# A change to a kernel

A Trainium2 kernel in Tile. Each change is traced through the code before it is run; then its result is given, and at the end why.

## The inputs

From the reference program:

~~~python
D_MODEL = 1024
BATCH = 1
SEQ = 2048
DEPTH = 1
N_META = 16
MIX_WIDTH = D_MODEL
POOL_WIDTH = MIX_WIDTH // 2
POOL_WINDOWS = (2, 4, 8, 16)
N_POOL_GROUPS = 4
POOL_GROUP = POOL_WIDTH // N_POOL_GROUPS
GLA_HEADS = 4
GLA_VDIM = MIX_WIDTH - POOL_WIDTH
GLA_HEAD_V = GLA_VDIM // GLA_HEADS
GLA_KDIM = GLA_VDIM // 2
GLA_HEAD_K = GLA_KDIM // GLA_HEADS
GATE_RANK = 16
GATE_NORMALIZER = 16.0
CHUNK = 64
N_GROUPS = 4
EXPERTS_PER_GROUP = 4
N_EXPERTS = N_GROUPS * EXPERTS_PER_GROUP
TOP_K_IN_GROUP = 2
EXPERT_HIDDEN = D_MODEL // 4
EPS = 1e-6
IN_COLS = POOL_WIDTH + 2 * GLA_KDIM + 2 * GLA_VDIM + GATE_RANK
SPLIT_POINTS = (POOL_WIDTH,
                POOL_WIDTH + GLA_KDIM,
                POOL_WIDTH + 2 * GLA_KDIM,
                POOL_WIDTH + 2 * GLA_KDIM + GLA_VDIM,
                POOL_WIDTH + 2 * GLA_KDIM + 2 * GLA_VDIM)
kernel_name = "hymba_pool_gla_hmoe_block"
_drawn_inputs = setup_inputs
def setup_inputs(seed: int = 0) -> dict:
    key = jax.random.key(seed)
    ks = jax.random.split(key, 20)
    n = jax.random.normal
    D = D_MODEL
    return {
        "x": n(ks[0], (BATCH, SEQ, D), jnp.float32),
        "meta_tokens": n(ks[1], (N_META, D), jnp.float32),
        "norm_mix_w": 1.0 + 0.05 * n(ks[2], (DEPTH, D), jnp.float32),
        "w_in": n(ks[3], (DEPTH, D, IN_COLS), jnp.float32) * D ** -0.5,
        "w_gate_up": n(ks[4], (DEPTH, GATE_RANK, GLA_KDIM), jnp.float32) * GATE_RANK ** -0.5,
        "b_gate": 0.1 * n(ks[5], (DEPTH, GLA_KDIM), jnp.float32),
        "gla_norm_w": 1.0 + 0.05 * n(ks[6], (DEPTH, GLA_HEAD_V), jnp.float32),
        "pool_w": n(ks[7], (DEPTH, N_POOL_GROUPS, POOL_GROUP, POOL_GROUP), jnp.float32) * POOL_GROUP ** -0.5,
        "pool_scale": 1.0 + 0.05 * n(ks[8], (DEPTH, POOL_WIDTH), jnp.float32),
        "w_out": n(ks[9], (DEPTH, MIX_WIDTH, D), jnp.float32) * MIX_WIDTH ** -0.5,
        "norm_ffn_w": 1.0 + 0.05 * n(ks[10], (DEPTH, D), jnp.float32),
        "w_router_group": n(ks[11], (DEPTH, D, N_GROUPS), jnp.float32) * D ** -0.5,
        "b_router_group": 0.01 * n(ks[12], (DEPTH, N_GROUPS), jnp.float32),
        "w_router_expert": n(ks[13], (DEPTH, D, N_EXPERTS), jnp.float32) * D ** -0.5,
        "b_router_expert": 0.01 * n(ks[14], (DEPTH, N_EXPERTS), jnp.float32),
        "w_expert_gate": n(ks[15], (DEPTH, N_EXPERTS, D, EXPERT_HIDDEN), jnp.float32) * D ** -0.5,
        "w_expert_up": n(ks[16], (DEPTH, N_EXPERTS, D, EXPERT_HIDDEN), jnp.float32) * D ** -0.5,
        "w_expert_down": n(ks[17], (DEPTH, N_EXPERTS, EXPERT_HIDDEN, D), jnp.float32) * EXPERT_HIDDEN ** -0.5,
        "final_norm_w": 1.0 + 0.05 * n(ks[18], (D,), jnp.float32),
    }
def setup_inputs(seed=0):
    import zlib
    import numpy as np
    out = dict(_drawn_inputs(seed))
    spreads = {}
    factors = {'b_router_group': 4.605, 'b_router_expert': 8.0}
    for name, (base, spread) in spreads.items():
        noise = np.random.default_rng([zlib.crc32(name.encode()), seed]).standard_normal(out[name].shape)
        drawn = base * np.exp(spread * noise) if base else spread * noise
        out[name] = __import__('jax').numpy.asarray(drawn.astype(out[name].dtype))
    for name, factor in factors.items():
        out[name] = (out[name] * factor).astype(out[name].dtype)
    return out
~~~

## The kernel

This version passes the check below. Parts that the changes do not touch are left out, as marked.

~~~python
import numpy as np
from contextlib import ExitStack
import concourse.bass as bass
import concourse.bacc as _bacc
import concourse.tile as _tile
from concourse import mybir
F32 = mybir.dt.float32
F32R = mybir.dt.float32r
BF = mybir.dt.bfloat16
I32 = mybir.dt.int32
AF = mybir.ActivationFunctionType
OP = mybir.AluOpType
AX = mybir.AxisListType
PSUM = bass.MemoryType.PSUM
DRAM = bass.MemoryType.DRAM
NT = 16
D = 1024
KB = 8
NMETA = 16
NE = 16
EPS = 1e-6
SCALE = 2.0 ** 26
CAP = 320
MEDIUM = 288
SMALL = 256
MID = 5
LARGE = 10
EARLY = 13
FIRST = 2
OOB = 4096.0
GB, RB = 6, 6
WRB = 5
def newton_rstd(nc, pool, name, ms, n, p=128, out=None):
    y = pool.tile([128, n], F32, name=f"{name}_y")[:p]
    t = pool.tile([128, n], F32, name=f"{name}_t")[:p]
    r = pool.tile([128, n], F32, name=f"{name}_r")[:p] if out is None else out
    nc.scalar.activation(y, ms, AF.Ln)
    nc.scalar.activation(y, y, AF.Exp, scale=-0.5)
    if n == 1:
        nc.vector.scalar_tensor_tensor(t, y, y, ms, op0=OP.mult, op1=OP.mult)
# ... lines 41 to 46 left out
def seed_rstd(nc, pool, ms, n, p=128):
    V = nc.vector
    y = pool.tile([128, n], F32, name="sr_y", bufs=3)[:p]
    t = pool.tile([128, n], F32, name="sr_t", bufs=3)[:p]
# ... lines 51 to 61 left out
def body(ctx, tc, I, O):
    nc = tc.nc
    V = nc.vector
    out = O["out"]
    per = ctx.enter_context(tc.tile_pool(name="per", bufs=1))
    dram = ctx.enter_context(tc.tile_pool(name="dram", bufs=1, space=DRAM))
    psum = ctx.enter_context(tc.tile_pool(name="psum", bufs=1, space=PSUM))
    raw = ctx.enter_context(tc.tile_pool(name="raw", bufs=3))
    c1 = ctx.enter_context(ExitStack())
    st = c1.enter_context(tc.tile_pool(name="st", bufs=1))
    we = c1.enter_context(tc.tile_pool(name="we", bufs=2))
    sl = c1.enter_context(tc.tile_pool(name="sl", bufs=1))
    wk = c1.enter_context(tc.tile_pool(name="wk", bufs=2))
    def bank(tag, shape=(128, 512)):
        return psum.tile(list(shape), F32, name=tag, bufs=2 if tag == "mm" else 1)
    def must_follow(ins, earlier):
        for o_ in earlier:
            tc.add_manual_dep(ins.ins, o_.ins.name,
                              mybir.DependencyInfo(mybir.DependencyClass.Sync, mybir.DependencyReason.DATA),
                              reason="rows written through indices")
    def queued_after(ins, earlier):
        tc.add_manual_dep(ins.ins, earlier.ins.name,
                          mybir.DependencyInfo(mybir.DependencyClass.NoSync, mybir.DependencyReason.DATA),
                          reason="order in the queue")
    def load_raw(src):
        r = raw.tile([128, 1024], F32, name="raw")
        nc.sync.dma_start(r, src)
        return r
    def split_scaled(hi, lo, src, s):
        return (nc.scalar.activation(hi, src, AF.Copy, scale=s),
                V.scalar_tensor_tensor(lo, src, s, hi.bitcast(F32), op0=OP.mult, op1=OP.subtract))
    def split(hi, lo, src, eng=None):
        return (nc.scalar.activation(hi, src, AF.Copy),
                (eng or V).tensor_tensor(lo, src, hi.bitcast(F32), op=OP.subtract))
    WP = [[per.tile([128, 1024], F32R, name=f"ws{k}{h}") for h in range(2)] for k in range(KB // 2)]
    WS = [[WP[k // 2][h][:, (k % 2) * 512:(k % 2) * 512 + 512] for h in range(2)] for k in range(KB)]
    WB = [[per.tile([128, 1060], F32R, name=f"wb{k}{h}") for h in range(2)] for k in range(KB)]
    nc.scalar.preload_act_table_set("natural_log_exp_and_others")
    X, R = {}, {}
    def load_x(t):
        xt = we.tile([128, KB, 128], F32, name="xt", bufs=1)
        nc.sync.dma_start(xt, I["xT"][t - 1])
        return xt
    def split_x(t, xt):
        c = slice(16 + 128 * ((t + 1) % 2), 144 + 128 * ((t + 1) % 2))
        X[t] = XH[:, :, c], XL[:, :, c]
        split(*X[t], xt)
    XM = st.tile([128, KB, 48], F32R, name="XM")
    XH = st.tile([128, KB, 272], F32R, name="XH")
    XL = st.tile([128, KB, 272], F32R, name="XL")
    vecs = per.tile([128, 3, KB], F32, name="vecs")
    nc.scalar.dma_start(vecs, I["vecs"])
    nm, nf, gn = vecs[:, 0, :], vecs[:, 1, :], vecs[:, 2, 0:1]
    ident = per.tile([128, 128], F32, name="ident")
# ... lines 116 to 118 left out
    caus_f = st.tile([128, 128], F32, name="caus_f")
# ... lines 120 to 123 left out
    def iota(name, n, step, base=0, pm=0, pool=per):
        a = pool.tile([128, n], F32, name=name)
        nc.gpsimd.iota(a, pattern=[[step, n]], base=base, channel_multiplier=pm, allow_small_or_imprecise_dtypes=True)
        return a
    iota16 = iota("iota16", 16, 1)
    FIXED = 2
    def by_expert(name, fixed, rest):
        a = sl.tile([128, 16], F32, name=name)
        nc.gpsimd.memset(a[:, :FIXED], fixed)
        nc.gpsimd.memset(a[:, FIXED:], rest)
        return a
# ... lines 135 to 141 left out
    counts = sl.tile([128, 16], F32, name="counts")
    place = per.tile([128, 16], F32, name="place")
    expert_at = per.tile([128, 16], I32, name="expert_at")
    desc4 = iota("desc4", 4, -1, base=4, pool=sl)
    tok_all = iota("tok_all", NT, 128, pm=1)
    ones_b = per.tile([128, 128], BF, name="ones_b")
    V.memset(ones_b, 1.0)
    before_b = per.tile([128, 128], BF, name="before_b")
    V.tensor_tensor(before_b, caus_f, ident, op=OP.subtract)
    sv_all = per.tile([128, NT, 8], F32, name="sv_all")
    nc.gpsimd.memset(sv_all, 0.0)
    tab = per.tile([128, 48, 8], I32, name="tab")
# ... lines 154 to 159 left out
    table = dram.tile([48 * 128, 8], I32, name="table")
    table_fill = nc.gpsimd.dma_start(table.rearrange("(p n) w -> p n w", n=48), tab)
    hn_dram = dram.tile([NT * 128, D], F32, name="hn_dram")
    oe = dram.tile([NT * 128, D], F32, name="oe")
    tab2 = dram.tile([128, 8], I32, name="tab2")
    y_dram = dram.tile([NT, 128, 512], F32, name="y_dram")
    reset = st.tile([128, 4, 64], F32, name="reset")
    V.memset(reset, 1.0)
    V.memset(reset[:, :, 0:1], 0.0)
    rstd_all = st.tile([128, NT + 1], F32, name="rstd_all")
    nrstd_all = st.tile([128, NT + 1], F32, name="nrstd_all")
    rl_all = sl.tile([128, NT, 20], F32, name="rl_all")
    r0 = st.tile([128, KB, 20], F32, name="r0")
    wgu = st.tile([17, 256], F32, name="wgu")
    bias_r = sl.tile([128, 20], F32, name="bias_r")
    wr = st.tile([128, KB, 20], F32, name="wr")
    wr2 = st.tile([128, KB, 52], F32R, name="wr2")
    pw = st.tile([128, 4, 128], F32, name="pw")
    scratch = [st.tile([128, 1536], F32, name="scr0"), st.tile([128, 1280], F32, name="scr1")]
# ... lines 179 to 182 left out
    UT = [a[:, 0:1088].rearrange("p (g t) -> p g t", g=4) for a in scratch]
    sc = st.tile([128, 4, 128], F32, name="sc")
    GA = [st.tile([17, 128], F32, name=f"ga{i}") for i in range(2)]
    S = [st.tile([128, 2, 128], F32, name=f"S{i}") for i in range(2)]
    acc = [sl.tile([128, 16], BF, name=f"acc{i}") for i in range(2)]
    rec = [sl.tile([128, 2, 8], I32, name=f"rec{i}") for i in range(3)]
# ... lines 189 to 196 left out
    def late_constants():
        nc.gpsimd.dma_start(wgu, I["wgu"])
        nc.gpsimd.dma_start(bias_r, I["rbias"].partition_broadcast(128))
        nc.gpsimd.dma_start(wr, I["wr"])
        nc.gpsimd.dma_start(pw, I["pw"])
        V.tensor_tensor(wr, wr, vecs[:, 1, :, None].to_broadcast([128, KB, 20]), op=OP.mult)
        V.tensor_tensor(pw, pw, vecs[:, 2, 1:5, None].to_broadcast([128, 4, 128]), op=OP.mult)
        V.tensor_copy(wr2[:, :, 20:32], iota16[:, None, 0:1].to_broadcast([128, KB, 12]))
        queued_after(split(wr2[:, :, 0:20], wr2[:, :, 32:52], wr)[0], marks[2])
    oe_ops, table_ops, out_ops = [], [], []
    marks = {}
    def load_rstd(t, load_after=(), square_after=None):
        n = 128 if t else NMETA
        xn = wk.tile([128, D], F32, name="xn")
        must_follow(nc.sync.dma_start(xn[:n], I["xn"][t - 1] if t else I["mn"]), load_after)
        sq = wk.tile([128, D], BF, name="sq", bufs=1)
        ss = wk.tile([128, 1], F32, name="ss")
        s_ = nc.scalar.activation(sq[:n], xn[:n], AF.Square, accum_out=ss[:n])
        if square_after:
            queued_after(s_, square_after)
        ms = wk.tile([128, 1], F32, name="ms")
        V.tensor_scalar(ms[:n], ss[:n], 1.0 / D, EPS, op0=OP.mult, op1=OP.add)
        r = newton_rstd(nc, wk, "rs", ms[:n], 1, n, rstd_all[:n, t:t + 1])
        V.tensor_scalar(nrstd_all[:n, t:t + 1], r, -1.0, None, op0=OP.mult)
    GROUPS = ((0, 0, 512), (1, 0, 512), (1, 512, 786), (1, 786, 1060))
    GROUPS_META = ((0, 0, 256), (1, 0, 264), (1, 264, 528))
    def proj_evac(t, i, p, after=None):
        def meta(dst, src):
            o_ = nc.scalar.activation(dst[:m], src[:m], AF.Copy, scale=rs)
            if after:
                must_follow(o_, after)
            V.scalar_tensor_tensor(dst[:m], src[32:48], rs, dst[:m], op0=OP.mult, op1=OP.add)
        m = 128 if t else NMETA
        rs = rstd_all[:m, t:t + 1]
        if i == 0:
            if t:
                kq = we.tile([128, 512], F32, name="kq")
                marks[t] = nc.scalar.activation(kq, p, AF.Copy, scale=rs)
                v = we.tile([128, 512], F32, name="v")
            else:
                kq = we.tile([128, 512], F32, name="kq0", tag="o2", bufs=1)
                meta(kq[:, :256], p[:, :256])
                v = wk.tile([128, 512], F32, name="v0", tag="y")
            g = we.tile([128, 16], F32, name="g") if t else kq[:, 256:272]
            G = e = None
            if t:
                G = wk.tile([128, 512], F32, name="G")
                e = we.tile([128, 512], F32, name="e", bufs=1)
# ... lines 245 to 254 left out
        if i == 1:
            nc.scalar.activation(v, p, AF.Copy, scale=rs)
            return
        a, b, o0 = (0, 258, 16) if i == 2 else (258, 512, 0)
        if i == 2:
            nc.scalar.activation(g, p[:, :16], AF.Copy, scale=rs)
        else:
            V.tensor_copy(rl_all[:, t - 1, :], p[:, 254:274])
        pr = p[:, o0:o0 + b - a]
        nc.scalar.activation(e[:, a:b], pr, AF.Exp, scale=nrstd_all[:, t:t + 1])
        V.tensor_scalar(e[:, a:b], e[:, a:b], 2.0 ** 60, 1.0, op0=OP.min, op1=OP.add)
        nc.scalar.activation(e[:, a:b], e[:, a:b], AF.Ln)
        nc.scalar.activation(e[:, a:b], e[:, a:b], AF.Exp, scale=-1.0)
        V.scalar_tensor_tensor(G[:, a:b], pr, rs, e[:, a:b], op0=OP.mult, op1=OP.mult)
    def proj_k(t, k, g, p):
# ... lines 270 to 281 left out
    def proj(t):
        for i, g in enumerate(GROUPS):
            p = bank(("mm", "mm", "m2", "mm")[i])
            for k in range(KB):
                proj_k(t, k, g, p)
            proj_evac(t, i, p)
# ... lines 288 to 292 left out
        after = None
# ... lines 294 to 305 left out
    def gla(t):
# ... lines 307 to 321 left out
        def wt(i):
            return scratch[0][:, i * 256:i * 256 + 256].rearrange("p (f t) -> p f t", f=2)[:, :, :n]
        la = wt(0)
        nc.scalar.activation(la, z, AF.Abs)
        nc.scalar.activation(la, la, AF.Exp, scale=-1.0)
        nc.scalar.activation(la, la, AF.Ln, bias=1.0)
        l2 = wt(1)
# ... lines 329 to 336 left out
        E1, E2, ke = wt(3), wt(4), wt(5)
        nc.scalar.activation(E1, b_, AF.Exp, scale=1.0 / 16.0)
        nc.scalar.activation(E2, b_, AF.Exp, scale=-1.0 / 16.0)
        if meta:
            V.tensor_mul(ke, tp[:, 0:2, :n], E2)
# ... lines 342 to 358 left out
        keT = we.tile([128, 2, 128], F32, name="keT", bufs=1)
        nc.scalar.activation(keT[:n], tk[:n], AF.Copy)
        if not meta:
            sp = bank("sp", (128, 4, 128))
            for f in range(2):
# ... lines 364 to 373 left out
        if t < NT:
# ... lines 375 to 377 left out
            if not meta:
                d2 = we.tile([128, 2], F32, name="d2")
# ... lines 380 to 390 left out
        o2 = we.tile([128, 4, 128], F32, name="o2", bufs=1)
        nc.scalar.activation(o2, o, AF.Square)
        so = we.tile([128, 4], F32, name="so")
        V.tensor_reduce(so, o2, axis=AX.X, op=OP.add)
        mo = we.tile([128, 4], F32, name="mo")
        V.tensor_scalar(mo, so, 1.0 / 128, EPS, op0=OP.mult, op1=OP.add)
        ro = newton_rstd(nc, we, "ro", mo, 4)
        y = wk.tile([128, 4, 128], F32, name="y")
# ... lines 399 to 402 left out
    def r0_part(jb):
        ps = bank("m2", (128, 256))
        for c in range(4):
            if c % 2 == 0:
                r = load_raw(I["woT"][jb, c // 2])
            h = wk.tile([128, 512], F32R, name="yh")
            l = wk.tile([128, 512], F32R, name="yL")
            queued_after(split(h, l, r[:, c % 2 * 512:c % 2 * 512 + 512])[0], marks[jb + 4])
            for d in range(2):
                k, cs = 2 * c + d, slice(d * 256, d * 256 + 256)
# ... lines 413 to 415 left out
        rt = we.tile([128, 256], F32, name="r0t", bufs=1)
# ... lines 417 to 423 left out
    def pool_weights():
        for k in range(KB):
            if k % 2 == 0:
                r = load_raw(I["wpool"][k // 2])
            split_scaled(WS[k][0], WS[k][1], r[:, k % 2 * 512:k % 2 * 512 + 512], nm[:, k:k + 1])
# ... lines 429 to 441 left out
    def load_pair(p):
        for t in (2 * p + 1, 2 * p + 2):
            split_x(t, load_x(t))
        rows = bank("tp")
        for t, c, n in ((0, 0, NMETA), (2 * p + 1, 16, 128), (2 * p + 2, 144, 128)):
            if t or not p:
                nc.tensor.transpose(rows[:, c:c + n], rstd_all[:n, t:t + 1].to_broadcast([n, 128]), ident[:n, :n])
        rb = we.tile([128, 272], F32, name="rb", bufs=1)
        c = 16 if p else 0
        nc.scalar.activation(rb[:, c:], rows[:, c:272], AF.Copy)
        X["rb"] = rb
    def load_rows(t):
        xn = wk.tile([128, D], F32, name="xn")
        nc.sync.dma_start(xn, I["xn"][t - 1])
        yl = we.tile([128, 512], F32, name="v")
        nc.sync.dma_start(yl, y_dram[t - 1])
        X[t] = xn, yl
# ... lines 459 to 475 left out
    def mix_y(t):
        yl = X[t][1]
        ty = bank("zg", (128, 4, 128))
        for b in range(4):
            nc.tensor.transpose(ty[:, b, :], yl[:, b * 128:(b + 1) * 128], ident)
        yh = wk.tile([128, 4, 128], F32R, name="yh")
        yL = wk.tile([128, 4, 128], F32R, name="yL")
        split(yh, yL, ty)
        X[t] = X[t] + (yh, yL)
    def pool_mix(t):
        if len(X[t]) == 2:
            mix_y(t)
        o = 128 * ((t + 1) % 2)
        ut = UT[(t - 1) // 2 % 2][:, :, o:o + 144]
        s2 = we.tile([128, 4, 144], F32, name="s2", tag="kq")
        V.tensor_add(s2[:, :, 2:144], ut[:, :, 2:144], ut[:, :, 1:143])
        s4 = we.tile([128, 3, 144], F32, name="s4", tag="e", bufs=1)
        V.tensor_add(s4[:, :, 4:144], s2[:, 1:4, 4:144], s2[:, 1:4, 2:142])
        s8 = we.tile([128, 2, 144], F32, name="s8", tag="keT", bufs=1)
        V.tensor_add(s8[:, :, 8:144], s4[:, 1:3, 8:144], s4[:, 1:3, 4:140])
        s16 = we.tile([128, 128], F32, name="s16", bufs=1)
        V.tensor_add(s16, s8[:, 1, 16:144], s8[:, 1, 8:136])
        pd = we.tile([128, 4, 128], F32, name="pd", tag="o2", bufs=1)
        for gi, sw in enumerate((s2[:, 0, 16:144], s4[:, 0, 16:144], s8[:, 0, 16:144], s16)):
            V.scalar_tensor_tensor(pd[:, gi, :], sw, 0.5 ** (gi + 1), ut[:, gi, 16:144], op0=OP.mult, op1=OP.subtract)
        ph = wk.tile([128, 4, 128], F32R, name="ph", tag="G")
        pl = wk.tile([128, 4, 128], F32R, name="pl", tag="y")
# ... lines 503 to 505 left out
    def out_proj(t, a):
        xn, _, yh, yL, ph, pl = X[t]
        if a == 0:
            OUT[t] = (wk.tile([128, 20], F32, name="lg"), wk.tile([128, 3], F32, name="s3"),
                      wk.tile([128, D], BF, name="sq", bufs=1))
# ... lines 511 to 524 left out
    def route_pick(t):
        T = lambda n, w, dt=F32: wk.tile([128, w], dt, name=n)
# ... lines 527 to 535 left out
        def first(out_, src, m):
            V.scalar_tensor_tensor(sc4, src, m, desc4, op0=OP.is_equal, op1=OP.mult)
            V.tensor_reduce(m4, sc4, axis=AX.X, op=OP.max)
            V.tensor_scalar(out_, sc4, m4, None, op0=OP.is_equal)
        V.tensor_reduce(gm, lg[:, 0:4], axis=AX.X, op=OP.max)
        first(ohg, lg[:, 0:4], gm)
        et = wk.tile([128, 4, 4], F32, name="et")
# ... lines 543 to 550 left out
        E = wk.tile([128, 2, 4, 4], F32, name="E")
# ... lines 552 to 555 left out
        A = T("A", 16, BF)
        V.tensor_tensor(A, Ef[:, 0], Ef[:, 1], op=OP.add)
        nc.scalar.activation(xn, xn, AF.Copy, scale=r)
        nc.scalar.dma_start(hn_dram[(t - 1) * 128:t * 128, :], xn)
        OUT[t] = lg, r, gm, m1, m2, Ef, A, xn
    def route_rest(t):
        T = lambda n, w, dt=F32: wk.tile([128, w], dt, name=n)
# ... lines 563 to 611 left out
        ix = T("ix", 2, I32)
        last = V.tensor_copy(ix, vv)
        V.scalar_tensor_tensor(den, p2, 1.0, sg, op0=OP.add, op1=OP.mult)
        V.reciprocal(w[:, 0:1], den)
# ... lines 616 to 625 left out
        for j in range(2):
# ... lines 627 to 631 left out
            table_ops.append(s_)
        oe_ops.append((-1, nc.gpsimd.dma_start(oe[i * 128:t * 128, :], xn)))
        if t == EARLY + 1:
            V.tensor_copy(acc[(i + 1) % 2], A)
        elif t < NT:
            V.tensor_tensor(acc[(i + 1) % 2], acc[i % 2], A, op=OP.add)
        V.tensor_copy(sv[:, 2:4], w)
# ... lines 639 to 648 left out
        V.tensor_copy(sv[:, 6:7], r)
        return last
    def rank_experts():
        n = NE - FIXED
        key = wk.tile([128, 16], F32, name="v16")
        V.scalar_tensor_tensor(key, counts, 16.0, iota16, op0=OP.mult, op1=OP.subtract)
        sq = wk.tile([128, 512], F32, name="sq", bufs=1)
# ... lines 656 to 664 left out
        at = wk.tile([128, 16], F32, name="t1")
        V.tensor_reduce(at[:, FIXED:], g, axis=AX.X, op=OP.add)
        V.tensor_copy(expert_at[:, FIXED:], at[:, FIXED:])
    DW = [[WB[4 + f][h][:, :1024] for h in range(2)] for f in range(2)]
# ... lines 669 to 676 left out
    def expert(e):
        if e < FIXED:
            return slice(e, e + 1)
        if e not in at_place:
            at_place[e] = nc.values_load(expert_at[0:1, e:e + 1], engines=(mybir.EngineType.SP,), min_val=0, max_val=NE - 1,
                                         skip_runtime_bounds_check_because="a permutation of the experts")
        return bass.ds(at_place[e], 1)
    def gate_slot(e, k):
        return WS[k] if e % 2 == 0 else [WB[k // 2][h][:, (k % 2) * 512:(k % 2) * 512 + 512] for h in range(2)]
    def load_chunks(n, pool=None):
        ops = []
        while len(chunks) < min(n, len(stream)):
            kind, e, i = stream[len(chunks)]
            if pool and len(chunks) % WRB % 2:
                r = pool.tile([128, 1024], F32, name="wr", bufs=WRB - 3)
            else:
                r = raw.tile([128, 1024], F32, name="raw")
            ops.append(nc.sync.dma_start(r, I["wgu_e" if kind == "g" else "wd_e"][expert(e), i][0]))
            chunks.append(r)
        return ops
    done = [0]
    def split_chunk(eng=None):
        r = chunks[done[0]]
        kind, e, i = stream[done[0]]
        done[0] += 1
        if kind == "d":
            hi, lo = DW[i]
        else:
            hi, lo = WP[i] if e % 2 == 0 else (WB[i][h][:, :1024] for h in range(2))
        return split(hi, lo, r, eng)
# ... lines 707 to 726 left out
    def rest_weights(ks):
        for k in ks:
            r = load_raw(I["wrest"][k])
            for c0, c1_, src, s in ((0, 512, r[:, :512], nm),
                                    (512, 528, wgr[:, k, :16], nm),
                                    (528, 1040, r[:, 512:1024], nm),
                                    (1040, 1060, wgr[:, k, 16:], nf)):
                ops = split_scaled(WB[k][0][:, c0:c1_], WB[k][1][:, c0:c1_], src, s[:, k:k + 1])
        return ops[:1]
# ... lines 736 to 739 left out
    for t in range(1, NT + 1):
        if 2 <= t < NT:
            split_x(t + 1, load_x(t + 1))
        if t > 2:
            proj(t)
        elif t == 1:
            gla(0)
        if 2 <= t < NT:
# ... lines 748 to 758 left out
    def before_block(b):
        out_weights((b,))
        if b == 3:
            mix_y(1)
# ... lines 763 to 765 left out
    for t in range(1, NT + 1):
        if t < NT:
            load_rows(t + 1)
        if t % 2 and t < NT - 1:
            pool_pair((t + 1) // 2)
            if t < NT - 3:
# ... lines 772 to 781 left out
        out_proj(t, 1)
        early = t % 2 and t < NT - 1
        if t > 1 and early:
            route_rest(t - 1)
        out_proj(t, 2)
        if not early:
            route_rest(t - 1)
        route_pick(t)
# ... lines 790 to 792 left out
    rank = per.tile([128, NT], F32, name="rank")
    fbase = per.tile([128, 1], F32, name="fbase")
    nbi = per.tile([128, 1], I32, name="nbi")
    def left_by(mk, j):
        sq = mk.tile([128, D // 2], F32, name="sq")
        who = sq[:, 256:512].rearrange("p (t e) -> p t e", t=NT)
        full, lev = sq[:, 112:112 + NT], sv_all[:, :, 4 + 3 * j]
        V.tensor_tensor(who, sv_all[:, :, j:j + 1].to_broadcast([128, NT, NE]), iota16[:, None, :].to_broadcast([128, NT, NE]),
                        op=OP.is_equal)
        V.tensor_tensor(who, who, place[:, None, :].to_broadcast([128, NT, NE]), op=OP.mult)
        V.tensor_reduce(full, who, axis=AX.X, op=OP.add)
        for at in (LARGE, MID):
            V.scalar_tensor_tensor(lev, full, float(at), lev, op0=OP.is_ge, op1=OP.add)
        V.tensor_scalar(lev, lev, 3.0, None, op0=OP.is_ge)
    def count_left(mk):
        sq = mk.tile([128, D // 2], F32, name="sq")
# ... lines 809 to 826 left out
    with ExitStack() as c2:
        me = c2.enter_context(tc.tile_pool(name="me", bufs=1, reuse_waits="tile"))
        mk = c2.enter_context(tc.tile_pool(name="mk", bufs=1, reuse_waits="tile"))
        xh0 = me.tile([128, KB, CAP], F32R, name="xh0")
        xl0 = me.tile([128, KB, CAP], F32R, name="xl0")
        xh1 = me.tile([128, 2, CAP], F32R, name="xh1")
        xl1 = me.tile([128, 2, CAP], F32R, name="xl1")
        XE = [[(xh0[:, k, :], xl0[:, k, :]) for k in range(KB)],
              [tuple(WB[6 + k // 3][h][:, (k % 3) * CAP:(k % 3 + 1) * CAP] for h in range(2)) for k in range(6)]
              + [(xh1[:, k, :], xl1[:, k, :]) for k in range(2)]]
        HB = me.tile([128, 2, 2 * CAP], F32R, name="HB")
        tab_e = me.tile([128, 2, 2, 8], I32, name="tab_e")
        hidden_done, evicted, low, scaled, high = [None], [None], [None], [None], [None]
        part = (0, 2, 1)
        JS = [(0, 1, 2) if e < LARGE else (0, 1) for e in range(NE)]
        FROM = [0 if e < MID else 32 if e < LARGE else 64 for e in range(NE)]
        ROWS = [(128, 128, 64 - c0) for c0 in FROM]
        COLS = [(64, 192, c0) for c0 in FROM]
        XG, RT = {0: {}, 1: {}}, {}
        def ind(out_, in_, idx, scatter, add=False):
            off = bass.IndirectOffsetOnAxis(ap=idx, axis=0)
            kw = {"compute_op": OP.add} if add else {}
            return nc.gpsimd.indirect_dma_start(
                out=out_, out_offset=off if scatter else None, in_=in_, in_offset=None if scatter else off,
                bounds_check=(out_ if scatter else in_).shape[0] - 1, oob_is_err=False, **kw)
        def col(e, j, w, f=False):
            return (tabf if f else tab)[:ROWS[e][j], NE * part[j] + e, w:w + 1]
        short = [me.tile([128, D], F32, name=f"xs{i}") for i in range(2)]
        for x in short:
            V.memset(x[64:128], 0.0)
        def row_tile(own=False):
            return mk.tile([128, D], F32, name="xr", bufs=RB) if own else me.tile([128, D], F32, name="xg", bufs=GB - 2)
        def gather(e):
            XG[e] = [row_tile(), row_tile(), short[e % 2]]
            return [ind(XG[e][j][:ROWS[e][j]], hn_dram, col(e, j, 0), False) for j in JS[e]]
        def transposes(e, k, js=None, after=None):
            js, cols, rows = js or JS[e], COLS[e], ROWS[e]
            p = bank(("tp", "zg")[k % 2])
            for j in sorted(js, key=lambda j: cols[j]):
                t_ = nc.tensor.matmul(p[:, cols[j]:cols[j] + 128], XG[e][j][:, k * 128:(k + 1) * 128], ident,
                                      start=True, stop=True, is_transpose=True, skip_group_check=True)
                if after:
                    must_follow(t_, [after])
            c0, c1_ = min(cols[j] for j in js), max(cols[j] + rows[j] for j in js)
            xh, xl = XE[e % 2][k]
            low[0] = split_scaled(xh[:, c0:c1_], xl[:, c0:c1_], p[:, c0:c1_], nf[:, k:k + 1])[1]
        def split_hidden(hb, h, c0, c1_):
            hi = hb[:, CAP:]
            nc.scalar.activation(hi[:, c0:c1_], h[:, c0:c1_], AF.Copy)
            o = max(c0, 64)
            hidden_done[0] = V.tensor_tensor(hb[:, o - 64:c1_ - 64], h[:, o:c1_], hi[:, o:c1_].bitcast(F32), op=OP.subtract)
            if c0 < 64:
                hidden_done[0] = V.tensor_tensor(hb[:, CAP - 64:CAP - c0], h[:, c0:64], hi[:, c0:64].bitcast(F32), op=OP.subtract)
        def gate_up(e, between):
            c0, c1_ = FROM[e], CAP
            for f in range(2):
                ps = []
                for b in range(2):
                    p = bank(("mm", "m2")[f * b])
                    c = slice(b * 256 + f * 128, b * 256 + f * 128 + 128)
                    for k in range(KB):
                        if k % 4 == 0:
                            between(f * 4 + b * 2 + k // 4)
                        wh, wl = gate_slot(e, k)[0][:, c], gate_slot(e, k)[1][:, c]
                        xh, xl = (x[:, c0:c1_] for x in XE[e % 2][k])
                        nc.tensor.matmul(p[:, c0:c1_], wh, xh, start=(k == 0), stop=False)
                        nc.tensor.matmul(p[:, c0:c1_], wh, xl, start=False, stop=False)
                        nc.tensor.matmul(p[:, c0:c1_], wl, xh, start=False, stop=(k == KB - 1))
                    ps.append(p)
                with tc.high_priority():
                    h = me.tile([128, CAP], F32, name="h")
                    nc.scalar.activation(h[:, c0:c1_], ps[0][:, c0:c1_], AF.Silu)
                    V.tensor_tensor(h[:, c0:c1_], ps[1][:, c0:c1_], h[:, c0:c1_], op=OP.mult)
                    split_hidden(HB[:, f], h, c0, c1_)
        gate_ops = [None] * KB
        def gate_rows(e, j, tag, between=None):
            n, p, c = ROWS[e][j], bank(tag), COLS[e][j]
            for k in range(KB):
                if between:
                    between(k)
                wh, wl = gate_slot(e, k)
                xh, xl = (x[:, c:c + n] for x in XE[e % 2][k])
                nc.tensor.matmul(p[:n], xh, wh, start=(k == 0), stop=False)
                nc.tensor.matmul(p[:n], xl, wh, start=False, stop=False)
                gate_ops[k] = nc.tensor.matmul(p[:n], xh, wl, start=False, stop=(k == KB - 1))
            return e, j, p
        def hidden_rows(e, j, p, after=None):
            n, o = ROWS[e][j], CAP + COLS[e][j]
            h = me.tile([128, CAP], F32, name="h")[:n, :256]
            nc.scalar.activation(h, p[:n, :256], AF.Silu)
            o_ = V.tensor_tensor(h, p[:n, 256:], h, op=OP.mult)
            if after:
                queued_after(o_, after)
            t = bank(("zg", "zg", "tp")[j], (128, 2, 256))
            for f in range(2):
                nc.tensor.transpose(t[:, f, :n], h[:, f * 128:f * 128 + 128], ident[:n, :n])
            high[0], hidden_done[0] = split(HB[:, :, o:o + n], HB[:, :, j * 128:j * 128 + n], t[:, :, :n])
        def add_oe(e, ins, gathers):
            for pe, o_ in oe_ops:
                if pe < 0 or (gathers and pe < e) or (not gathers and pe == 100 + e == 99 + NE):
                    must_follow(ins, [o_])
                else:
                    tc.declare_no_dep(ins.ins, o_.ins, reason="rows of other tokens")
            oe_ops.append((100 + e if gathers else e, ins))
        def down(e, js=None):
            js, rows, cols = js or JS[e], ROWS[e], COLS[e]
            ahead = e == NE - 1
            if e not in RT:
                RT[e] = short if e == LARGE else [row_tile(True) for j in JS[e]]
            tags = ("sp", "o", "ds", "m2") if e >= LARGE else ("sp", "o", "ds", "tp", "zg", "m2") if e else ("mm", "mm", "ds", "m2", "ds", "m2")
            units = [(j, a, bank(tags[2 * j + a])) for j in js for a in range(2)]
            def mms(u, f):
                j, a, p = u
                c = slice(a * 512, a * 512 + 512)
                dh, dl = DW[f][0][:, c], DW[f][1][:, c]
                o = CAP + cols[j]
                hh, hl = HB[:, f, o:o + rows[j]], HB[:, f, j * 128:j * 128 + rows[j]]
                if j < 2:
                    p = p[:rows[j]]
                    nc.tensor.matmul(p, hh, dh, start=(f == 0), stop=False)
                    nc.tensor.matmul(p, hl, dh, start=False, stop=False)
                    nc.tensor.matmul(p, hh, dl, start=False, stop=(f == 1))
                else:
                    nc.tensor.matmul(p, HB[:, f, CAP - 64:CAP + 64], dh, start=(f == 0), stop=False, skip_group_check=True)
                    nc.tensor.matmul(p[:rows[2]], hh, dl, start=False, stop=(f == 1), skip_group_check=True)
            def evac(u):
                j, a, p = u
                n, c = rows[j], slice(a * 512, a * 512 + 512)
                x, w = RT[e][j][:n, c], col(e, j, 3, True)
                if ahead:
                    V.scalar_tensor_tensor(x, p[:n], w, x, op0=OP.mult, op1=OP.add)
                    sq = mk.tile([128, D], BF, name="sq")
                    nc.scalar.activation(sq[:n, c], x, AF.Square, accum_out=SL[e % 2][:n, j, a:a + 1])
                    if (e, j) == (NE - 1, 0):
                        V.tensor_tensor(short[0][:, c], x, fw[:, c], op=OP.mult)
                else:
                    evicted[0] = nc.scalar.activation(x, p[:n], AF.Copy, scale=w)
                if j == 2:
                    V.scalar_tensor_tensor(x, p[128 - n:], w, x, op0=OP.mult, op1=OP.add)
                x = RT[e][j]
                if a and e < NE - 1:
                    add_oe(e, ind(oe, x[:n], col(e, j, 1), True, add=not ahead), False)
                if a and e and not ahead:
                    add_oe(e, ind(x[:n], oe, col(e, j, 2), False, add=True), True)
                if a and (e, j) == (NE - 1, 1):
                    for i in range(2):
                        finish_row(e, i)
            for u in units:
                mms(u, 0)
            for u in units:
                mms(u, 1)
                evac(u)
        def square(e, j, after=None):
            n = ROWS[e][j]
            sq = mk.tile([128, D], BF, name="sq")
            s_ = nc.scalar.activation(sq[:n], RT[e][j][:n], AF.Square, accum_out=SS[e % 2][:n, part[j]:part[j] + 1])
            if after:
                queued_after(s_, after)
            else:
                must_follow(s_, hidden_done)
        def scale_out(e, j, r):
            n, x = ROWS[e][j], RT[e][j]
            o_ = V.scalar_tensor_tensor(x[:n], x[:n], r[:n], fw[:n], op0=OP.mult, op1=OP.mult)
            store(e, j, x)
            return o_
        def store(e, j, x):
            s_ = ind(out, x[:ROWS[e][j]], col(e, j, 2), True)
            for o_ in out_ops:
                tc.declare_no_dep(s_.ins, o_.ins, reason="rows of other tokens")
            out_ops.append(s_)
        def finish(e, after=None):
            ms = mk.tile([128, 3], F32, name="ms", bufs=2)
            o_ = V.scalar_tensor_tensor(ms, SS[e % 2], SCALE / D, tabf.rearrange("p (j e) w -> p j e w", e=NE)[:, :, e, 4], op0=OP.mult, op1=OP.add)
            if after:
                queued_after(o_, after)
            r = seed_rstd(nc, mk, ms, 3)
            return [lambda j=j: scale_out(e, j, r[:, part[j]:part[j] + 1]) for j in JS[e]]
        def finish_row(e, j):
            n = ROWS[e][j]
            q = SL[e % 2][:n, j]
            ms = mk.tile([128, 1], F32, name="msl", bufs=3)[:n]
            V.tensor_scalar(ms, q[:, 0:1], SCALE / D, col(e, j, 4, True), op0=OP.mult, op1=OP.add)
            V.scalar_tensor_tensor(ms, q[:, 1:2], SCALE / D, ms, op0=OP.mult, op1=OP.add)
            r = seed_rstd(nc, mk, ms, 1, n)
            if (e, j) != (NE - 1, 0):
                return scale_out(e, j, r)
            x = short[0]
            nc.scalar.activation(x, x, AF.Copy, scale=r)
            store(e, j, x)
        by_place = tab.rearrange("p (j e) w -> p j e w", e=NE)
        table_by = table.rearrange("(p j e) w -> p j e w", j=3, e=NE)
        def load_places(lo, hi, which):
            must_follow(nc.sync.dma_start(by_place[:, :, lo:hi], table_by[:, :, which]), table_ops)
        def fix_words(lo, hi, at):
            n = hi - lo
            w = tabf.rearrange("p (j e) w -> p j e w", e=NE)[:, :, lo:hi]
            sq = mk.tile([128, D // 2], F32, name="sq")
            eq = sq[:, :3 * n * NE].rearrange("p (j e x) -> p j e x", j=3, e=n)
            second = sq[:, 384:384 + 3 * n].rearrange("p (j e) -> p j e", j=3)
            full = [128, 3, n, NE]
            V.tensor_tensor(eq, w[:, :, :, 5:6].to_broadcast(full), iota16[:, None, None, :].to_broadcast(full), op=OP.is_equal)
            V.tensor_tensor(eq, eq, at[:, None, None, :].to_broadcast(full), op=OP.mult)
            V.tensor_reduce(second, eq, axis=AX.X, op=OP.add)
            V.tensor_tensor(second, second, iota16[:, None, lo:hi].to_broadcast([128, 3, n]), op=OP.is_lt)
            V.scalar_tensor_tensor(by_place[:, :, lo:hi, 2], second, -OOB, w[:, :, :, 6], op0=OP.mult, op1=OP.add)
            V.tensor_scalar(second, second, OOB, -OOB, op0=OP.mult, op1=OP.add)
            V.tensor_tensor(by_place[:, :, lo:hi, 1], second, w[:, :, :, 6], op=OP.add)
        table_rows = table.rearrange("(p n) w -> p n w", n=48)
        s_ = nc.gpsimd.dma_start(tab_e, table_rows.rearrange("p (j e) w -> p j e w", e=NE)[:, 0:2, 0:2])
        must_follow(s_, table_ops[:2 * EARLY])
        for o_ in table_ops[2 * EARLY:]:
            tc.declare_no_dep(s_.ins, o_.ins, reason="other slots")
        for e in range(2):
            for j in (0, 2):
                XG[e][j] = short[e] if j == 2 else row_tile()
                ind(XG[e][j][:ROWS[e][j]], hn_dram[:EARLY * 128], tab_e[:ROWS[e][j], part[j], e, 0:1], False)
        for e in range(2):
            XG[e][1] = row_tile()
# ... lines 1045 to 1055 left out
        for e in range(FIXED, NE):
            load_places(e, e + 1, expert(e))
        first_rows = [ind(XG[e][1], hn_dram, col(e, 1, 0), False) for e in range(2)]
        gather(2)
        fw = mk.tile([128, D], F32, name="fw")
        must_follow(nc.sync.dma_start(fw, I["fnw"].partition_broadcast(128)), first_rows)
        SL = [mk.tile([128, 2, 2], F32, name=f"SL{i}") for i in range(2)]
        SS = [mk.tile([128, 3], F32, name=f"SS{i}") for i in range(2)]
        for i in range(2):
            V.memset(SS[i], 1.0)
        def early_rest(k):
            if k < 2:
                for op in split_chunk():
                    must_follow(op, [routed])
            if k in (1, 2):
                hidden_rows(*early[k - 1])
            if k >= 4:
                for i in range(2 * k - 8, 2 * k - 6):
                    transposes(0, i, (1,))
        early_1 = [gate_rows(1, 0, "sp"), gate_rows(1, 2, "o", early_rest)]
        fix_words(0, FIXED, iota16)
        down(0, (0, 2))
        for e in range(NE):
            def between(i):
                if e + 1 < NE and i % 2 == 0:
                    for k in range(i, i + 2):
                        transposes(e + 1, k, None if e else (1,))
                if e == 1 and i in (2, 6):
                    fix_words(*((2, 9) if i == 2 else (9, 16)), place)
                if e == 0:
                    if i == 0:
                        for op in load_chunks(10 + WRB, mk):
                            must_follow(op, first_rows)
                else:
                    if done[0] < len(stream) and (i < 2 if e == NE - 1 else i in (0, 1, 2, 3, 4, 6)):
                        gate = stream[done[0]][0] == "g"
                        for op in split_chunk():
                            if gate:
                                must_follow(op, hidden_done)
                        load_chunks(done[0] + WRB, mk)
                if e > LARGE + 1 and i == 2:
                    for scale in finish(e - 2, low[0]):
                        scaled[0] = scale()
                if e == NE - 1 and i == 1:
                    RT[e] = [row_tile(True) for j in JS[e]]
                    for j in JS[e]:
                        add_oe(e, ind(RT[e][j][:ROWS[e][j]], oe, col(e, j, 0), False), True)
            if e == NE - 1:
                first = gate_rows(e, 0, "mm", between)
                rest = []
                def between_last(k):
                    if k == 1:
                        with tc.high_priority():
                            hidden_rows(*first, scaled[0])
                    if k == 2:
                        for j in JS[e - 1]:
                            square(e - 1, j, high[0])
                        rest.extend(finish(e - 1, hidden_done[0]))
                        rest.pop(0)()
                second = gate_rows(e, 1, "mm", between_last)
                with tc.high_priority():
                    hidden_rows(*second)
                queued_after(rest[0](), hidden_done[0])
                down(e, (0,))
                down(e, (1,))
                break
            if e > 1:
                gate_up(e, between)
            else:
                late_rows = gate_rows(e, 1, "mm", between)
                for todo in (early_1 if e else []) + [late_rows]:
                    hidden_rows(*todo)
            if e + 3 < NE:
                gather(e + 3)
            late = e > LARGE
            if e > 1 and not late:
                for j in JS[e - 1]:
                    square(e - 1, j)
            down(e, None if e else (1,))
            if late:
                for j in JS[e - 1]:
                    square(e - 1, j, evicted[0])
            elif e > 1:
                for scale in finish(e - 1):
                    scale()
            if e in (3, 5):
                left_by(mk, (e - 3) // 2)
            if e == 7:
                count_left(mk)
    nb = nc.values_load(nbi[0:1, 0:1], min_val=0, max_val=NT, skip_runtime_bounds_check_because="a sum of sixteen zeros and ones")
    with tc.For_i(0, nb) as _:
        with ExitStack() as c3:
            fk = c3.enter_context(tc.tile_pool(name="fk", bufs=1))
            rinit = fk.tile([128, 8], I32, name="rinit")
            rif = rinit.bitcast(F32)
            V.memset(rinit, 0)
            V.memset(rinit[:, 1:2], int(OOB))
            V.memset(rif[:, 6:7], 1.0)
            nc.gpsimd.dma_start(tab2, rinit)
            rc = fk.tile([128, NT, 8], I32, name="rc2")
            rf = rc.bitcast(F32)
            for c in range(2):
                V.tensor_copy(rc[:, :, c], tok_all)
                V.tensor_copy(rf[:, :, 2 + c], sv_all[:, :, c])
                V.tensor_copy(rf[:, :, 4 + c], sv_all[:, :, 2 + c])
                V.tensor_copy(rf[:, :, 6 + c], sv_all[:, :, 5 + c])
            ixf = fk.tile([128, NT], F32, name="ixf")
            in_ = fk.tile([128, NT], F32, name="in_")
            V.tensor_scalar(ixf, rank, fbase, None, op0=OP.subtract)
            V.tensor_scalar(in_, ixf, 0.0, None, op0=OP.is_ge)
            V.tensor_mul(in_, in_, sv_all[:, :, 4])
            V.tensor_scalar(in_, in_, -1.0e6, 1.0e6, op0=OP.mult, op1=OP.add)
            ixi = fk.tile([128, NT], I32, name="ixi")
            V.scalar_tensor_tensor(ixi, ixf, 0.0, in_, op0=OP.max, op1=OP.add)
            V.tensor_scalar(fbase, fbase, 128.0, None, op0=OP.add)
            for t in range(NT):
                nc.gpsimd.indirect_dma_start(
                    out=tab2, out_offset=bass.IndirectOffsetOnAxis(ap=ixi[:, t:t + 1], axis=0),
                    in_=rc[:, t, :], in_offset=None, bounds_check=127, oob_is_err=False)
            ti = fk.tile([128, 8], I32, name="ti")
            tf = ti.bitcast(F32)
            nc.gpsimd.dma_start(ti, tab2)
            x = fk.tile([128, D], F32, name="fx")
            nc.gpsimd.indirect_dma_start(
                out=x, out_offset=None, in_=hn_dram, in_offset=bass.IndirectOffsetOnAxis(ap=ti[:, 0:1], axis=0),
                bounds_check=NT * 128 - 1, oob_is_err=False)
            cw = fk.tile([128, 16], F32, name="cw")
            cv = fk.tile([128, 16], F32, name="cv")
            V.tensor_scalar(cw, iota16, tf[:, 2:3], tf[:, 4:5], op0=OP.is_equal, op1=OP.mult)
            V.tensor_scalar(cv, iota16, tf[:, 3:4], tf[:, 5:6], op0=OP.is_equal, op1=OP.mult)
            V.tensor_add(cw, cw, cv)
            V.tensor_scalar(cw, cw, tf[:, 7:8], None, op0=OP.mult)
            xT = fk.tile([128, KB, 128], F32, name="fxT")
            for k in range(KB):
                p = bank(("tp", "zg")[k % 2])
                nc.tensor.transpose(p[:, :128], x[:, k * 128:(k + 1) * 128], ident)
                nc.scalar.activation(xT[:, k, :], p[:, :128], AF.Copy, scale=nf[:, k:k + 1])
            for e in range(16):
                wg = fk.tile([128, KB, 512], F32, name="fwg", bufs=2)
                for k in range(KB):
                    nc.sync.dma_start(wg[:, k, :], I["wgu_e"][e, k // 2, :, k % 2 * 512:k % 2 * 512 + 512])
                wd = fk.tile([128, 2, D], F32, name="fwd", bufs=2)
                nc.sync.dma_start(wd, I["wd_e"][e].rearrange("f p d -> p f d"))
                hT = fk.tile([128, 2, 128], F32, name="fhT", bufs=2)
                for f in range(2):
                    ps = []
                    for b in range(2):
                        p = bank(("mm", "m2")[f * b])
                        for k in range(KB):
                            c0 = b * 256 + f * 128
                            nc.tensor.matmul(p[:, :128], wg[:, k, c0:c0 + 128], xT[:, k, :], start=(k == 0), stop=(k == KB - 1))
                        ps.append(p)
                    nc.scalar.activation(hT[:, f, :], ps[0][:, :128], AF.Silu)
                    V.tensor_tensor(hT[:, f, :], ps[1][:, :128], hT[:, f, :], op=OP.mult)
                for a in range(2):
# ... lines 1211 to 1215 left out
            ft = fk.tile([128, D], F32, name="ft")
            ss = fk.tile([128, 1], F32, name="fss")
# ... lines 1218 to 1257 left out
def kernel(**inputs):
# ... lines 1259 to 1261 left out
    for name, a in layout(inputs).items():
        arrays[f"in_{name}_dram"] = a
        aps[name] = nc.dram_tensor(f"in_{name}_dram", a.shape, mybir.dt.from_np(a.dtype), kind="ExternalInput").ap()
    out = nc.dram_tensor("out_0_dram", (1, NT * 128, D), F32, kind="ExternalOutput").ap()
# ... lines 1266 to 1271 left out
~~~

## The check

Each version is built for the chip and then run in the instruction-level simulator with its race detector on. The run must end, and the outputs must be finite and agree with the reference within bounds. A version can fail by a data race, a semaphore race, a deadlock, NaN or inf, wrong values, a read of memory that it has not written, or a refusal by the build. The simulator fills memory that was never written with NaN and refuses most reads of bytes that still belong to an earlier tile. Tile gives a tile its slot at its first write; tiles of one tag take their slots in the order in which the code first writes them, while other ready work may be reordered; a deadlock over slots is found when the kernel is built.

## Change 1, to the kernel above

~~~diff
--- before.py
+++ after.py
@@ -928,7 +928,7 @@
                 else:
                     tc.declare_no_dep(ins.ins, o_.ins, reason="rows of other tokens")
             oe_ops.append((100 + e if gathers else e, ins))
-        def down(e, js=None):
+        def down(e, js=None, behind=None):
             js, rows, cols = js or JS[e], ROWS[e], COLS[e]
             ahead = e == NE - 1
             if e not in RT:
@@ -965,7 +965,11 @@
                     V.scalar_tensor_tensor(x, p[128 - n:], w, x, op0=OP.mult, op1=OP.add)
                 x = RT[e][j]
                 if a and e < NE - 1:
-                    add_oe(e, ind(oe, x[:n], col(e, j, 1), True, add=not ahead), False)
+                    stored = behind() if behind and j == JS[e][-1] else None
+                    to_oe = ind(oe, x[:n], col(e, j, 1), True, add=not ahead)
+                    if stored:
+                        queued_after(to_oe, stored)
+                    add_oe(e, to_oe, False)
                 if a and e and not ahead:
                     add_oe(e, ind(x[:n], oe, col(e, j, 2), False, add=True), True)
                 if a and (e, j) == (NE - 1, 1):
@@ -1128,14 +1132,22 @@
             if e + 3 < NE:
                 gather(e + 3)
             late = e > LARGE
+            amid = MID < e < LARGE
             if e > 1 and not late:
-                for j in JS[e - 1]:
+                for j in JS[e - 1][:2 if amid else 3]:
                     square(e - 1, j)
-            down(e, None if e else (1,))
+            def store_last():
+                square(e - 1, JS[e - 1][-1], evicted[0])
+                n, last = len(out_ops), oe_ops[-1][1]
+                for scale in finish(e - 1):
+                    scale()
+                queued_after(out_ops[n], last)
+                return out_ops[-1]
+            down(e, None if e else (1,), store_last if amid else None)
             if late:
                 for j in JS[e - 1]:
                     square(e - 1, j, evicted[0])
-            elif e > 1:
+            elif e > 1 and not amid:
                 for scale in finish(e - 1):
                     scale()
             if e in (3, 5):
~~~

### Trace

1. The hunks, in order.
- Hunk 1: `down` gains the argument `behind=None`. No buffer is touched.
- Hunk 2: in `evac`, on the last `j` with `a == 1`, `behind()` is traced before the scatter-add into `oe`, and that scatter gets a NoSync edge after `stored`. It touches `oe`, `oe_ops`, `RT[e][j]` (tag `xr`, RB = 6 slots) and the GpSimd queue.
- Hunk 3: `amid = MID < e < LARGE`, so e = 6, 7, 8, 9. For these only `square(e-1, 0)` and `square(e-1, 1)` stay before `down`. `square(e-1, 2)`, `finish(e-1)` and the stores to `out` move into `store_last`. It touches `SS[(e-1)%2]`, tags `sq`, `ms`, `sr_y`, `sr_t`, `RT[e-1]`, `out_ops`. PSUM banks are unchanged.

2. When does `behind()` run? For e in 6..9, `JS[e] = (0, 1, 2)`, so `JS[e][-1] = 2`. The units are (0,0), (0,1), (1,0), (1,1), (2,0), (2,1), and `a and j == 2` holds once, at (2,1). For e = 2..5 and e = 10 the slice `[:3]` covers everything as before. `JS[e-1]` has three entries for e-1 = 5..8, so `[:2]` drops exactly j = 2, which `store_last` squares.

3. Slots of `xr`. RT[0] takes three tiles at `down(0, (0, 2))`, and RT[1] to RT[9] take three each. With six slots, RT[e] needs the slots that RT[e-2] frees, and RT[e-1] stays live beside it.
- e = 6: RT[6] is first written in `evac` by `nc.scalar.activation(x, p[:n], AF.Copy, scale=w)`. RT[4] is freed by the stores of `finish(4)`, traced at the end of e = 5, which is not amid.
- e = 7: RT[5] is freed by `finish(5)`, now inside `down(6)`, still before `down(7)`.
- e = 9: RT[7] is freed inside `down(8)`.
- e = 10: `RT[e] = short`, no `xr` slot. RT[11] takes two slots that RT[8] freed inside `down(9)`.
Does `finish(e-1)` wait on something that needs its own slots? It follows `evicted[0]`, the write of RT[e][2] columns 512:1024, whose slot comes from RT[e-2]. Live tiles stay at six and no slot cycle forms.

4. Is `SS` complete before it is read? `square` writes `SS[e % 2][:n, part[j]]` with `part = (0, 2, 1)`: j = 0 to column 0, j = 1 to column 2, j = 2 to column 1. At e = 6 columns 0 and 2 of SS[1] are written before `down(6)`, and column 1 is the first line of `store_last`. The read `scalar_tensor_tensor(ms, SS[e % 2], ...)` in `finish(5)` is traced afterwards, so Tile tracks the read-after-write. For expert 5, `ROWS = (128, 128, 32)`; rows 32..127 of column 1 hold the `memset` 1.0 or an earlier finite sum, as before. The next writer of SS[1] is `square(7, 0)` at e = 8, after this read.

5. The moved square changes its ordering branch: with `after = evicted[0]` it takes `queued_after` and loses `must_follow(s_, hidden_done)`. Was that wait protecting data? The square reads `RT[e-1][2][:n]`, last written by the gather-add `ind(x[:n], oe, col(e, j, 2), False, add=True)` in `down(e-1)`, a tracked SBUF tile write. It writes `sq` and `SS`, both tracked. `hidden_done` guards `HB`, which the square does not touch. `evicted[0]` is a ScalarE activation, the same engine as the square. `evicted[0]` itself follows the f = 1 matmuls that read `HB`, so the square lands later than before.

6. Tag `sq` in `mk`, one slot. `ahead` is false for e = 6..9, so `evac` allocates no `sq`. The order at e = 7 is square(6,0), square(6,1), square(6,2) inside `down`, then `count_left(mk)`. Each is finished with its tile before the next is written. The body of `count_left` is left out; its position after these is unchanged.

7. Can the new queue edges close a cycle? At e = 6, unit (2,1), `oe_ops` ends with scatter(6,0), gather(6,0), scatter(6,1), gather(6,1), so `last` = gather-add (6,1).
- Edge A: store(5,0) = `out_ops[n]` follows gather(6,1). That gather depends on evac (1,1), scatter(6,1) through the write-after-read on RT[6][1], and the `must_follow` on scatters with `pe < 6`. None depends on stores of expert 5.
- Edge B: scatter(6,2) follows store(5,2) = `out_ops[-1]`. That store depends on `scale_out`, `seed_rstd`, `ms`, square(5,2), `evicted[0]`. None depends on scatter(6,2).
Both edges point from a later traced GpSimd DMA to an earlier one, and the argument order matches the definition `queued_after(ins, earlier)`. `oe_ops[-1][1]` and `out_ops[...]` are instruction objects with `.ins`. The graph stays acyclic for e = 7, 8, 9 by the same pattern.

8. Does edge A contradict a `declare_no_dep`? Those pair `out` stores with `out` stores, `oe` accesses with `oe` accesses, and `table` accesses with `table` accesses. Edge A joins an `out` store with an `oe` gather, edge B an `oe` scatter with an `out` store. No pair carries both.

9. Does `oe` ordering change? `to_oe` is created first and `add_oe(e, to_oe, False)` is still called on it before any other `oe` access is traced. `behind()` runs before `to_oe` exists and touches only `out`, so `oe_ops` has the same sequence as before. The Trainium skill, DMA: Bandwidth & Descriptors, says two DMAs on one queue are not ordered and only a completion wait orders them. The new NoSync edges therefore guarantee nothing about data, and nothing relies on them: the `oe` read-after-write still rests on `must_follow(ins, [o_])` for `pe < e`.

10. Values. `scale_out(e-1, j, r)` scales RT[e-1][j] in place after its square, since the square's read is traced earlier. The closure reads `e` while the same loop trip is running. The store indices `col(e-1, j, 2)` are written by `fix_words` at e = 1, well before. Each of experts 5..8 is finished once: `elif e > 1 and not amid` skips the old call. Expert 4 finishes at e = 5 and expert 9 at e = 10 by the old path; `late` is false there and `amid` is false.

11. Neighbours on the engines. On VectorE the `finish` chain follows the j = 2 add `p[128 - n:]` into RT[e][2]; different tiles. `evac` rebinds `x = RT[e][j]` before `behind()`, and `scale_out` has its own local `x`. Tags `ms` (2 slots) and `sr_y`, `sr_t` (3 slots) are used once for each of experts 5..8, in unchanged order; the rest of `seed_rstd` is left out. No tile is added, so space is unchanged.

12. Weighing. No certain fault was found. The riskiest items are the moved `square(e-1, 2)` without `hidden_done`, closed by the tracked gather-add write into RT[e-1][2], and a possible slot deadlock on `xr`, closed because RT[e] takes the slots of RT[e-2], freed one trip earlier. The forecast is a pass.

Verdict before the run: it passes the check (chance of passing: 88 in 100).

### Result

The version failed with a data race.

~~~text
RaceCondition: Single-core race (core 0)
READ(xr_10756) without proper synchronization with prior op WRITE(xr_10756) that updates DMASW5_49 to 304, but this READ only waited on DMASW5_49 >= 288. Both are SDMA packets (numbered per (queue, engine) ring, over the whole run, in the order their producers registered them): prior is packets on SWDGE queue 0 (qPoolDynamic) engines 0,1,2,3,4,5,6,7,8,9,10,11,12,13,14,15 (#149 on engine 0); current is packets on SWDGE queue 0 (qPoolDynamic) engines 0,1,2,3,4,5,6,7,8,9,10,11,12,13,14,15 (#153 on engine 0): same ring (engine 0), but no packet from #149 up to (not including) #153 carries DMB, and [cut]
Prior Instruction I-10849 :  PL DMACopy wait:S[DVE_49]>=2224 out=[dt.float32@xr_10756_set:[[1024, 32], [1, 1024]]] in=[dt.float32@oe_164_set:[[1024, 2048], [1, 1024]], dt.int32@tab_155_set+178:[[384, 32], [1, 1]], R[Pool_val_2047_10847]] queue=qPoolDynamic mode=Copy oob_is_err=False cce_op=AluOpType.add single_packet=False ant_dge_precooked=False  update:S[DMASW5_49]+=16
Current Instruction I-10846 :  PL DMACopy wait:S[DMASW1_49]>=304 out=[dt.float32@oe_164_set:[[1024, 2048], [1, 1024]]] in=[dt.float32@xr_10756_set:[[1024, 32], [1, 1024]], dt.int32@tab_155_set+177:[[384, 32], [1, 1]], R[Pool_val_2047_10844]] queue=qPoolDynamic mode=Copy oob_is_err=False cce_op=AluOpType.add single_packet=False ant_dge_precooked=False  update:S[DMASW1_49]+=16
~~~

## Trying a fix

I-10846 is the scatter-add from `xr_10756` into `oe`; its index offset 177 = 8*(16+6)+1 is `col(6, 2, 1)`. I-10849, at offset 178, is the gather-add `col(6, 2, 2)` into the same tile. Although traced later, the gather was issued first (#149 before #153), and the scatter waited only for 288 of the gather's 304 on DMASW5_49.

`add_oe` calls `declare_no_dep` for this pair, since `pe == e`; that also drops the write-after-read on `RT[6][2]`. Only issue order remained, enough because a ring orders a later write after an earlier read. `queued_after(to_oe, stored)` delays the scatter alone, so the gather overtakes it.

The repair here orders the gather after the delayed scatter. A real wait for that pair, replacing its exemption, keeps the stores' place; e = 7, 8, 9 share it. Undelayed scatters keep their code.

~~~diff
--- before.py
+++ after.py
@@ -922,7 +922,7 @@
                 nc.tensor.transpose(t[:, f, :n], h[:, f * 128:f * 128 + 128], ident[:n, :n])
             high[0], hidden_done[0] = split(HB[:, :, o:o + n], HB[:, :, j * 128:j * 128 + n], t[:, :, :n])
-        def add_oe(e, ins, gathers):
+        def add_oe(e, ins, gathers, delayed=None):
             for pe, o_ in oe_ops:
-                if pe < 0 or (gathers and pe < e) or (not gathers and pe == 100 + e == 99 + NE):
+                if o_ is delayed or pe < 0 or (gathers and pe < e) or (not gathers and pe == 100 + e == 99 + NE):
                     must_follow(ins, [o_])
                 else:
@@ -972,5 +972,5 @@
                     add_oe(e, to_oe, False)
                 if a and e and not ahead:
-                    add_oe(e, ind(x[:n], oe, col(e, j, 2), False, add=True), True)
+                    add_oe(e, ind(x[:n], oe, col(e, j, 2), False, add=True), True, to_oe if stored else None)
                 if a and (e, j) == (NE - 1, 1):
                     for i in range(2):
~~~

The gather-add for j = 2 of experts 6 to 9 now waits for its own scatter's completion, so it cannot be issued first. The added edge runs from a later traced DMA to an earlier one, as do the change's two queue edges, so no cycle appears; no tile or space is added. The remaining risk is a fault of the moved square or stores that the first race hid; their tiles are tracked, so a pass is likely. Chance of passing: 87 in 100.

The patched version passed the check.

The run confirms that holding the gather behind its delayed scatter ends the race and that the moved square and stores pass; the patched version was not run on a chip. It cures the fault and keeps the change, but gives up the overlap of that scatter with its gather. Pairs with an undelayed scatter still rest on issue order; dropping the exemption wherever `pe == e` in `add_oe` would bind them too.

## Why change 1 failed

Where no other edge orders the two instructions, a `declare_no_dep` frees them from each other, also on the SBUF tile. Within one ring a later write comes after an earlier read, but a read is not ordered after an earlier write; the Trainium skill, DMA: Bandwidth & Descriptors, asks for a completion wait there. Chip harm is unsettled: `fix_words` sets words 1 and 2 4096 apart, so no row is in bounds for both.

The trace in hindsight. Step 7 went wrong: "That gather depends on evac (1,1), scatter(6,1) through the write-after-read on RT[6][1]". That dependency was assumed, without reading what `add_oe` does for `pe == e`.

Step 8 had these declarations in hand, "`oe` accesses with `oe` accesses", but asked only whether a new edge contradicts one. It did not notice that the scatter and gather of one `(e, j)` also share the SBUF tile `x`.

Step 9's "`oe_ops` has the same sequence as before" holds for trace order only. No step asked what could overtake the scatter that edge B delays, and step 12 therefore ranked the wrong risks. The trace named no fault at all, and the patched version needed only an order for that one pair.

To carry over. When a change adds a queue edge or a wait that delays one DMA, list the later-traced DMAs that share any tile with it and check whether `declare_no_dep` covers the pair. If it does and no other edge orders the two, the later one is free to overtake, on the SBUF tile as well as on the DRAM tensor whose rows the reason speaks of.
